# A change to a kernel

A Trainium2 kernel in raw Bass. Each change is traced through the code before it is run; then its result is given, and at the end why.

## The inputs

From the reference program:

~~~python
D_MODEL = 1024
BATCH = 1
SEQ = 256
DEPTH = 4
N_MIXERS = 3
N_GDN = (DEPTH + 2) // 3
N_SB = (DEPTH + 1) // 3
N_DSA = DEPTH // 3
D_FF = 2816
NORM_EPS = 1e-6
ROPE_THETA = 500000.0
Q_BLOCK = 128
GDN_HEADS = 8
GDN_HEAD_DIM = 128
GDN_DIM = GDN_HEADS * GDN_HEAD_DIM
GDN_CONV = 4
GDN_CHUNK = 64
GDN_IN = 4 * GDN_DIM + 2 * GDN_HEADS
SB_HEADS = 8
SB_HEAD_DIM = 128
SB_DIM = SB_HEADS * SB_HEAD_DIM
DSA_HEADS = 8
DSA_Q_RANK = 384
DSA_KV_RANK = 256
DSA_ROPE_DIM = 32
DSA_NOPE_DIM = 96
DSA_QK_DIM = DSA_ROPE_DIM + DSA_NOPE_DIM
DSA_V_DIM = 128
DSA_IDX_HEADS = 8
DSA_IDX_DIM = 64
DSA_TOPK_MAX = 256
DSA_IN = DSA_Q_RANK + DSA_KV_RANK + DSA_ROPE_DIM + DSA_IDX_DIM + DSA_IDX_HEADS
DEPTH_2 = 2
GRID_W = 64
CTX_LEN = 256
N_SUB = 3
NA_HEADS = 8
NA_HEAD_DIM = 64
NA_KH = 8
NA_KW = 16
ML_HEADS = 4
ML_HEAD_DIM = 128
ML_CHUNK = 128
ROPE_THETA_2 = 10000.0
SG_CHUNK = 128
SG_WIDTH = 2048
SG_GROUPS = 8
NA_WIDTH = NA_HEADS * NA_HEAD_DIM
ML_WIDTH = ML_HEADS * ML_HEAD_DIM
def setup_inputs(seed=0):
    out = dict(first_inputs(seed))
    for name, value in second_inputs(seed + 1).items():
        if name != "x":
            out[name + "_2"] = value
    return out
def setup_inputs(seed=0):
    import zlib
    import numpy as np
    out = dict(_drawn_inputs(seed))
    spreads = {}
    factors = {'dsa_cq_norm': 3.309,
     'dsa_ckv_norm': 8.0,
     'dsa_kidx_norm': 3.391,
     'na_rpb_2': 47.613,
     'ml_head_g_2': 8.0,
     'sg_ln_g_2': 8.0,
     'sg_ln_b_2': 40.959,
     'sg_b_s_2': 3.888}
    for name, (base, spread) in spreads.items():
        noise = np.random.default_rng([zlib.crc32(name.encode()), seed]).standard_normal(out[name].shape)
        drawn = base * np.exp(spread * noise) if base else spread * noise
        out[name] = jnp.asarray(drawn.astype(out[name].dtype))
    for name, factor in factors.items():
        out[name] = (out[name] * factor).astype(out[name].dtype)
    return out
~~~

## The kernel

This version passes the check below. Parts that the changes do not touch are left out, as marked.

~~~python
import math
import concourse.bass as bass
from concourse import mybir
from contextlib import ExitStack
FP32 = mybir.dt.float32
FP32R = mybir.dt.float32r
ALU = mybir.AluOpType
ACT = mybir.ActivationFunctionType
AX = mybir.AxisListType
P = 128
D = 1024
KD = D // P
T = 256
TT = T // P
FF = 2816
EPS = 1e-6
CH = 256
NCH = FF // CH
NFT = FF // P
RING = 3
# ... lines 21 to 25 left out
UPB = 3
PB = 512
PLAN = [("ffn", 0), ("gdn", 0), ("ffn", 1), ("ffn", 2), ("sb", 0), ("ffn", 3), ("ffn", 4), ("dsa", 0),
# ... lines 29 to 32 left out
CTX_FFN = 8
NORMS = {"ffn": 1, "gdn": 1, "sb": 1, "dsa": 1, "ctx": 0, "even": 2, "sgu": 1, "final": 0}
def places():
    out, loads, mixer_loads, norms, ffns, updates = [], 0, 0, 0, 0, 0
    for kind, n in PLAN:
        layer = sum(k in ("gdn", "sb", "dsa") for k, _ in PLAN[:len(out)])
        out.append(dict(kind=kind, n=n, load=loads, mixer_load=mixer_loads, norm=norms, layer=layer, ffn=ffns,
                        update=updates))
# ... lines 41 to 46 left out
PLACES = places()
# ... lines 48 to 56 left out
C_IDENT = 0
C_NHALF = 128
C_ONES = 192
# ... lines 60 to 71 left out
NCONST = C_SBNEG + P
# ... lines 73 to 111 left out
def build(nc, A, out):
    ctx = ExitStack()
    def sb(name, shape):
        return ctx.enter_context(nc.sbuf_tensor(name, shape, FP32))
    def sem(name):
        return ctx.enter_context(nc.semaphore(name))
    with ExitStack() as shared:
        hT = shared.enter_context(nc.sbuf_tensor("hT", [P, KD, T], FP32))
        arena = shared.enter_context(nc.sbuf_tensor("arena", [P, ARENA], FP32))
        aT = shared.enter_context(nc.sbuf_tensor("aT", [P, UPB, T], FP32))
    def parts(name, shape):
        return ctx.enter_context(nc.sbuf_tensor(name, shape, FP32R))
# ... lines 124 to 129 left out
        def take(self, *shape):
            n = math.prod(shape)
            ap = both[:, self.at:self.at + n]
            self.at += n
            return ap.rearrange("p (a b) -> p a b", b=shape[1])
    pieces = Pieces()
    h_hi = pieces.take(KD, T)
    pieces.at = PARTS - 2 * GU_SLOTS * GU - 2 * UPB * D - 2 * UPB * T - KD * T
# ... lines 138 to 147 left out
    x_sb = sb("x_sb", [P, TT, D])
# ... lines 149 to 151 left out
    consts = sb("consts", [P, NCONST])
# ... lines 153 to 156 left out
    gain = sb("gain", [P, KD, NGAIN])
    ps = ctx.enter_context(nc.psum_tensor("ps", [P, 8, PB], FP32))
    ident = consts[:, C_IDENT:C_IDENT + P]
# ... lines 160 to 165 left out
    load_done = [sem(f"load_done{i}") for i in range(RING)]
    load_used = sem("load_used")
    x_ready = sem("x_ready")
    sumsq_ready = sem("sumsq_ready")
    rstd_ready = sem("rstd_ready")
# ... lines 171 to 176 stand in the diff
    down_done = sem("down_done")
    tail_done = sem("tail_done")
    row_loaded = sem("row_loaded")
# ... lines 180 to 198 left out
    def wait_loaded(pe, load):
        pe.wait_ge(load_done[load % RING], 48 * (load // RING + 1))
    def wait_slot_free(sp, load):
        before = load - RING
        if before < 0:
            return
        at = [at for at in PLACES if at["load"] <= before and LOADS[at["kind"]]][-1]
# ... lines 206 to 224 left out
    QUARTERS = [(t, h, slice(h * PB, (h + 1) * PB)) for t in range(TT) for h in range(2)]
    NQ = len(QUARTERS)
# ... lines 227 to 230 left out
    def row_load(sp, at):
        kind, n = at["kind"], at["n"]
        if kind == "final":
            src = A["final_g_2"] if n else A["final_norm"]
        elif kind == "ffn":
            src = A["ffn2_norm" if n % 2 else "ffn1_norm"][n // 2]
        else:
            src = A["mix_norm"][at["layer"]]
        sp.dma_start(f_row[:, :], src.partition_broadcast(P)).then_inc(row_loaded, 16)
    def next_row_sp(sp, at):
        n = row_use(at) + 1
        sp.wait_ge(xn_ready, NQ * (at["norm"] + 1))
        row_load(sp, [a for a in PLACES if (a["kind"], a["n"]) == ROWED[n]][0])
    def norm_act(act, at, k=0, src=x_sb):
        n = at["norm"] + k
        for q, (t, h, cols) in enumerate(QUARTERS):
            if src is not x_sb:
                if at["kind"] == "ffn":
                    act.wait_ge(ctx_loaded, 16)
                    act.wait_ge(x_ready, NQ * at["update"])
                else:
                    act.wait_ge(ctx_ready, q + 1)
                    if at["update"]:
                        act.wait_ge(x_ready, NQ * at["update"])
            elif at["update"]:
                act.wait_ge(x_ready, NQ * (at["update"] - 1) + q + 1)
            else:
                act.wait_ge(x_loaded, 16)
            if n:
                act.wait_ge(turned, NQ * n)
            if at["kind"] == "ffn" and at["n"] == CTX_FFN + 1:
                act.wait_ge(ctx_ready, NQ)
# ... lines 263 to 267 left out
    def norm_pool(pool, at, k=0):
        for t in range(TT):
            pool.wait_ge(sumsq_ready, NQ * (at["norm"] + k) + 2 * t + 2)
# ... lines 271 to 273 left out
            nc.gpsimd.tensor_tensor(r, r, consts[:, C_NHALF:C_NHALF + 1], ALU.pow).then_inc(rstd_ready, 1)
    def scale_dve(q, src, row=False):
        t, h, cols = QUARTERS[q]
        if row:
            ins = nc.vector.scalar_tensor_tensor(out=xn[:, t, cols], in0=src[:, t, cols], scalar=rstd[:, t:t + 1],
                                                 in1=f_row[:, cols], op0=ALU.mult, op1=ALU.mult)
        else:
            ins = nc.vector.tensor_scalar(xn[:, t, cols], src[:, t, cols], rstd[:, t:t + 1], None, ALU.mult)
        ins.then_inc(xn_ready, 1)
    def norm_row_dve(dve, at):
        dve.wait_ge(row_loaded, 16 * (row_use(at) + 1))
        for t in range(TT):
# ... lines 286 to 310 stand in the diff
                eng.wait_ge(turned, NQ * at["norm"] + q + 1)
                dst = hT[:, 4 * h:4 * h + 4, t * P:(t + 1) * P]
                if half:
                    nc.vector.tensor_copy(dst, turned_ps(q)).then_inc(hT_ready, 1)
                else:
                    nc.scalar.activation(dst, turned_ps(q), ACT.Copy).then_inc(hT_ready, 1)
    def norm_pe(pe, at, k=0):
        n = at["norm"] + k
        for q, (t, h, _) in enumerate(QUARTERS):
            pe.wait_ge(xn_ready, NQ * n + q + 1)
            for c in range(4):
# ... lines 322 to 327 stand in the diff
            gu, down = (A["ffn2_w_gu"], A["ffn2_w_down"]) if second else (A["ffn1_w_gu"], A["ffn1_w_down"])
            return gu[i], down[i]
        l, j = {8: (0, 0), 9: (0, 0), 10: (0, 1), 11: (1, 0), 12: (1, 1)}[n]
        return A["ffn_w_in_2"][l, j], A["ffn_w_out_2"][l, j]
    def ffn_sp(sp, at):
# ... lines 333 to 335 left out
        def load(first, it=None):
            g = at["load"] + first
            s = g % RING
            if it is None:
                wait_slot_free(sp, g)
                col, chunk = first * CH, first
            else:
                sp.wait_ge(down_lower, NFT * at["ffn"] + 2 * (first - RING + 1) + it * (2 * RING))
                col, chunk = first * CH + it * (RING * CH), it * RING + first
            for side in range(2):
                sp.dma_start(part(g, side).rearrange("p (k f) -> p k f", k=KD),
                             gu_v[:, :, bass.ds(col + side * FF, CH)]).then_inc(load_done[s], 16)
# ... lines 348 to 373 left out
    def gu_upper_act(act, at, j, it=None):
        g, f = at["load"] + j // 2, NFT * at["ffn"] + j
        if j % 2 == 0:
            act.wait_ge(load_done[g % RING], count(48 * (g // RING + 1), it, 48))
        if f >= GU_SLOTS:
            act.wait_ge(up_done, count(f - GU_SLOTS + 1, it, 2 * RING))
        nc.scalar.activation(blocks(gu_hi[:, f % GU_SLOTS, :]), gu_raw(g, j), ACT.Copy).then_inc(gu_upper, 1)
    def down_upper_act(act, at, j, it=None):
        g, f = at["load"] + j // 2, NFT * at["ffn"] + j
        if f >= UPB:
            act.wait_ge(down_done, count(f - UPB + 1, it, 2 * RING))
        nc.scalar.activation(down_hi[:, f % UPB, :], down_raw(g, j), ACT.Copy).then_inc(down_upper, 1)
    def gu_lower_dve(dve, at, j, it=None):
        g, f = at["load"] + j // 2, NFT * at["ffn"] + j
        dve.wait_ge(gu_upper, count(f + 1, it, 2 * RING))
        nc.vector.tensor_tensor(blocks(gu_lo[:, f % GU_SLOTS, :]), gu_raw(g, j), blocks(gu_hi[:, f % GU_SLOTS, :]),
                                ALU.subtract).then_inc(gu_lower, 1)
    def down_lower_dve(dve, at, j, it=None):
        g, f = at["load"] + j // 2, NFT * at["ffn"] + j
        dve.wait_ge(down_upper, count(f + 1, it, 2 * RING))
# ... lines 394 to 397 left out
    def split_first_act(act, at):
        last = last_step(at)
# ... lines 400 to 406 stand in the diff
        elif last is not None and last["kind"] == "ctx":
            act.wait_ge(mod_ready, 1)
# ... lines 409 to 414 left out
                gu_lower_dve(dve, at, j)
    def ffn_pe(pe, at):
# ... lines 417 to 422 stand in the diff
            f = f0 + i
            pe.wait_ge(gu_lower, count(f + 1, it, step))
# ... lines 425 to 427 left out
            for side in range(2):
                dst = ps[:, 4 + i % UPB, side * T:(side + 1) * T]
                for k in range(KD):
                    m = side * KD + k
                    if i == 0 and side == 0 and k % 4 == 0:
                        pe.wait_ge(h_split, NQ * at["ffn"] + NQ - 1 + k // 4)
                    nc.tensor.matmul(dst, w_u[:, m, :], h_hi[:, k, :], start=(k == 0), stop=False)
                    nc.tensor.matmul(dst, w_u[:, m, :], h_lo[:, k, :], start=False, stop=False)
                    ins = nc.tensor.matmul(dst, w_l[:, m, :], h_hi[:, k, :], start=False, stop=(k == KD - 1))
            ins.then_inc(up_done, 1)
        def down(i, it=None, first=False):
# ... lines 439 to 445 left out
        def quarter(i, w_u, w_l, q, first, last):
            t, h, cols = QUARTERS[q]
            tokens, dst = slice(t * P, (t + 1) * P), ps[:, q, :]
# ... lines 449 to 466 left out
        for q in range(NQ):
# ... lines 468 to 473 left out
            if q < NQ - 1:
# ... lines 475 to 477 left out
    def ffn_act(act, at):
        split_first_act(act, at)
        norm_act(act, at, src=x_ctx if at["n"] == CTX_FFN else x_sb)
# ... lines 481 to 488 stand in the diff
        def tile(i, it):
            act.wait_ge(up_done, count(f0 + i + 1, it, 2 * RING))
            if f0 + i >= UPB:
                act.wait_ge(act_done, count(f0 + i - UPB + 1, it, 2 * RING))
            nc.scalar.activation(silu[:, i % UPB, :], ps[:, 4 + i % UPB, 0:T], ACT.Silu).then_inc(silu_done, 1)
            if i == 0 and it is None and at["n"] >= 8:
                gate_act(act, at)
        ffn_tiles(act, at, tile, gu_upper_act, down_upper_act)
    def ffn_tiles(eng, at, tile, gu_split, down_split, more=None):
        end = NFT + GU_SLOTS * is_ffn(next_step(at))
        def both(i, it=None):
            if it is None and i >= NFT - 2:
# ... lines 501 to 506 left out
            if it is not None or i + GU_SLOTS < end:
# ... lines 508 to 511 left out
        with eng.Fori(0, ITERS - 1) as it:
            for u in range(2 * RING):
                both(2 * PEEL + u, it)
                if more is not None:
                    more(eng, at, u, it)
        for u in range(2 * RING):
# ... lines 518 to 523 stand in the diff
            split_first_dve(dve, at)
# ... lines 525 to 533 stand in the diff
            nc.vector.tensor_tensor(h_lo[part_], turned_ps(q), h_hi[part_], ALU.subtract).then_inc(h_split, 1)
        def tile(i, it):
            a, f, step = silu[:, i % UPB, :], f0 + i, 2 * RING
# ... lines 537 to 558 left out
    def add_to_x(dve, done, dst, factor, row=None, signal=None):
        for q, (t, h, cols) in enumerate(QUARTERS):
            dve.wait_ge(*done[q])
            src = ps[:, q, :]
            if row is not None:
                dve_steps.done(dve, nc.vector.tensor_tensor(xn[:, t, cols], src, row[:, cols], ALU.mult))
                src = xn[:, t, cols]
            nc.vector.scalar_tensor_tensor(out=dst[:, t, cols], in0=src, scalar=factor, in1=dst[:, t, cols],
                                           op0=ALU.mult, op1=ALU.add).then_inc(signal or x_ready, 1)
    GH = 8
# ... lines 569 to 573 left out
        def take(self, *shape):
            n = 1
            for s in shape:
                n *= s
            ap = arena[:, self.at:self.at + n]
            self.at += n
            assert self.at <= ARENA
            if len(shape) == 2:
                ap = ap.rearrange("p (a b) -> p a b", b=shape[1])
            if len(shape) == 3:
                ap = ap.rearrange("p (a b c) -> p a b c", b=shape[1], c=shape[2])
            return ap
    MIXERS = [a for a in PLACES if a["kind"] in ("gdn", "sb", "dsa", "even", "sgu")]
    MIX_IN = {"gdn": 4, "sb": GH, "dsa": GH, "even": 4, "sgu": 0}
    def mix_in_before(at):
        return sum(MIX_IN[a["kind"]] for a in MIXERS[:MIXERS.index(at)])
    def w_out_sp(sp, at, first, w, tiles=KD, per_load=4):
        w_v = w.rearrange("(k p) d -> p k d", p=P)
        for n in range(tiles // per_load):
            g = at["load"] + first + n
            wait_slot_free(sp, g)
            for m, (a, b) in enumerate(((0, 1), (1, 2), (2, per_load))):
                sp.dma_start(slot(g)[:, a * D:b * D].rearrange("p (k d) -> p k d", d=D),
                             w_v[:, per_load * n + a:per_load * n + b, :]).then_inc(load_done[g % RING], 16)
    def w_out_pe(pe, at, first, lhs, tiles=KD, per_load=4):
        if lhs is hT:
            pe.wait_ge(mix_in_ready, mix_in_before(at) + MIX_IN[at["kind"]])
        def matmul(k, q):
            t, h, _ = QUARTERS[q]
            g = at["load"] + first + k // per_load
            col = (k % per_load) * D + h * PB
            return nc.tensor.matmul(ps[:, q, :], lhs[:, k, t * P:(t + 1) * P], slot(g)[:, col:col + PB],
                                    start=(k == 0), stop=(k == tiles - 1), skip_group_check=True)
# ... lines 607 to 613 left out
        wait_loaded(pe, at["load"] + first + tiles // per_load - 1)
        for q in range(NQ):
            for k in range(tiles - per_load, tiles):
                ins = matmul(k, q)
            ins.then_inc(mix_out_done if q < NQ - 1 else load_used, 1)
# ... lines 619 to 621 left out
        before = (NQ - 1) * MIXERS.index(at)
# ... lines 623 to 625 left out
    def bc_mid(ap, n):
        return ap[:, None, :].to_broadcast([P, n, ap.shape[1]])
    def col(name, n=P):
        return consts[:, name:name + n]
    NQKV, LEVELS = 24, 7
    HG = 2
    GW = 4 * P
    car = Carve()
# ... lines 634 to 697 left out
    SCHED = [(t, step - LAG * t) for step in range(LEVELS + LAG) for t in range(TT) if 0 <= step - LAG * t < LEVELS]
# ... lines 699 to 701 left out
    MERGES = [(t, lv) for t, lv in SCHED if lv]
    def at_merge(j, t, lv, hg):
        return len(MERGES) * HG * j + MERGES.index((t, lv)) * HG + hg + 1
    def gdn_sp_(sp, at):
# ... lines 706 to 709 left out
        for n in range(4):
            g = at["load"] + n
            wait_slot_free(sp, g)
            for m in range(3):
                cols(g, m, (3 * n + m) * CH).then_inc(load_done[g % RING], 16)
        g = at["load"] + 4
        wait_slot_free(sp, g)
        for m in range(3):
            cols(g, m, 3 * D + m * CH).then_inc(load_done[g % RING], 16)
        g = at["load"] + 5
        wait_slot_free(sp, g)
        cols(g, 0, 3 * D + 3 * CH).then_inc(load_done[g % RING], 16)
        cols(g, 1, 4 * D, 16).then_inc(load_done[g % RING], 32)
        w_out_sp(sp, at, 6, A["gdn_w_out"][at["n"]])
        next_row_sp(sp, at)
    def gdn_pe(pe, at):
        j = at["n"]
        norm_pe(pe, at)
        pe.wait_ge(hT_ready, h_before(at) + NQ)
# ... lines 729 to 797 left out
        nc.tensor.matmul(ps[:, 7, 80:88], col(C_ONES), g_g[:, 0:8], start=True, stop=True).then_inc(gdn_gates, 1)
# ... lines 799 to 820 left out
        def wide_level(t, lv):
            now = SCHED.index((t, lv))
            last = SCHED[now - 1] if now else None
# ... lines 824 to 836 left out
        def merge(t, lv):
            last = MERGES.index((t, lv)) - 1
# ... lines 839 to 854 left out
        def solve(t, hg):
            bank = 6 if t == 0 else 4
# ... lines 857 to 983 left out
        act_steps.done(act, nc.scalar.activation(g_t2, g_t1, ACT.Exp, scale=-1.0))
        nc.scalar.activation(g_A, g_rows[:, j, 8:16], ACT.Exp)
        nc.scalar.activation(g_t1, g_t2, ACT.Ln, bias=1.0).then_inc(gdn_gates, 1)
# ... lines 987 to 1018 left out
        for q, (t, h, _) in enumerate(QUARTERS):
# ... lines 1020 to 1181 left out
    car = Carve()
# ... lines 1183 to 1320 left out
    QR, KVR, RD, IDX, IH = 384, 256, 32, 64, 8
# ... lines 1322 to 1324 left out
    car = Carve()
# ... lines 1326 to 1337 left out
    car = Carve()
    d_s = car.take(3, SC)
    d_pT = car.take(3, SC)
    car = Carve()
# ... lines 1342 to 1397 left out
    def dsa_pe(pe, at):
# ... lines 1399 to 1477 left out
        for i in range(GH + 2):
# ... lines 1479 to 1493 left out
            if i >= 2:
                h = i - 2
                bank, pT = ps[:, 4 + h % 2, :], d_pT[:, h % 3, :]
# ... lines 1497 to 1503 left out
    def dsa_act(act, at):
# ... lines 1505 to 1544 left out
        for n in range(8):
            t, half = n // 2 % 2, n % 2
            act.wait_ge(dsa_qTps, n + 1)
            rows, dst = (IDX, d_qiT) if n < 4 else (P, d_qT)
            nc.scalar.activation(dst[0:rows, 4 * half:4 * half + 4, t * P:(t + 1) * P],
                                 ps[0:rows, n % 4, :].rearrange("p (h c) -> p h c", c=P), ACT.Copy,
                                 scale=1.0 if n < 4 else float(P) ** -0.5).then_inc(dsa_qT, 1)
# ... lines 1552 to 1583 left out
    def dsa_dve(dve, at):
# ... lines 1585 to 1612 left out
        for t in range(TT):
# ... lines 1614 to 1617 left out
            for half in range(2):
                q = ps[:, 2 * t + half, :].rearrange("p (h c) -> p h c", c=P)
                dst = d_q[:, t, half * PB:(half + 1) * PB].rearrange("p (h c) -> p h c", c=P)
# ... lines 1621 to 1623 left out
            dst = d_qi[:, t, :].rearrange("p (h c) -> p h c", c=IDX)
# ... lines 1625 to 1680 left out
    def dsa_pool(pool, at):
# ... lines 1682 to 1686 left out
        nc.gpsimd.tensor_tensor(d_ss, d_ss, consts[:, C_NHALF:C_NHALF + 6], ALU.pow).then_inc(dsa_rs, 1)
# ... lines 1688 to 1691 left out
    MC = 2 * P
# ... lines 1693 to 1695 left out
    x_ctx = arena[:, 0:TT * D].rearrange("p (t d) -> p t d", t=TT)
# ... lines 1697 to 1702 left out
    amp = sb("amp", [P, 8, KD])
# ... lines 1704 to 1714 left out
    GATES = {("ffn", 8): (0, 0, 1, 0.5), ("ffn", 9): (0, 0, 0, 0.5), ("even", 0): (0, 1, 0, 1.0),
# ... lines 1716 to 1719 left out
    def mod_cols(layer, vector, cond):
        return mod[:, layer, vector * KD:(vector + 1) * KD, cond]
    def gate_pe(pe, at):
        layer, j, cond, _ = GATES[at["kind"], at["n"]]
# ... lines 1724 to 1730 left out
    def gate_act(act, at):
        n = gate_use(at)
        act.wait_ge(gate_ps, n + 1)
        nc.scalar.activation(gate_row[:, :], ps[:, 0:2, :].rearrange("p a b -> p (a b)"), ACT.Copy,
                             scale=GATES[at["kind"], at["n"]][3]).then_inc(gate_ready, 1)
    def mod_pool(pool, at):
# ... lines 1737 to 1740 left out
        def load_a(first, it=None):
            col = (6 * f + 2 * first) * P if it is None else it * MC + (6 * f + 2 * first) * P
            pool.dma_start(m_w[0], w[0][:, :, bass.ds(col, MC)]).then_inc(m_loaded[0], 32)
        def load_b(first, it=None):
            col = (9 * f + 3 * first) * P if it is None else it * (3 * P) + (9 * f + 3 * first) * P
            pool.dma_start(m_w[1], w[1][:, :, bass.ds(col, MC)]).then_inc(m_loaded[1], 16)
# ... lines 1747 to 1751 left out
        if at["update"]:
            pool.wait_ge(x_ready, NQ * at["update"])
# ... lines 1754 to 1756 left out
        pool.wait_ge(h_split, NQ * (f + 1))
# ... lines 1758 to 1769 left out
        for n, (chunk, cond, at_u) in enumerate(M_PIECES):
# ... lines 1771 to 1787 left out
    def mod_pe(pe, at, u, it):
        for n, (chunk, cond, at_u) in enumerate(M_PIECES):
# ... lines 1790 to 1792 left out
            to = {"a": [it * 2 + 6 * cond, it * 2 + (6 * cond + 1)], "b": [it * 3 + 15, it * 3 + 16],
# ... lines 1794 to 1798 left out
    def mod_dve(dve, at):
# ... lines 1800 to 1804 left out
        if f == 7:
            for n in range(8):
                l, j, cond = (n // 3, n % 3, 0) if n < 6 else (0, n - 6, 1)
# ... lines 1808 to 1813 left out
    def ctx_sp(sp, at):
        sp.wait_ge(m_sum, 2 + 8 * M_FFN)
        sp.dma_start(x_ctx, A["ctx_2"][0].rearrange("(t p) d -> p t d", p=P)).then_inc(ctx_loaded, 16)
    def ctx_pe(pe, at):
        pe.wait_ge(mod_ready, 1)
    def final_sp(sp, at):
        if at["n"]:
            for t in range(TT):
                sp.wait_ge(x_ready, NQ * at["update"] + 2 * t + 2)
                sp.dma_start(out[0, t * P:(t + 1) * P, :], x_sb[:, t, :]).then_inc(out_done, 16)
    def final_act(act, at):
        for t in range(TT):
            act.wait_ge(x_ready, NQ * (at["update"] - 1) + 2 * t + 2)
            nc.scalar.activation(xn[:, t, :], x_sb[:, t, :], ACT.Square, accum_out=sumsq[:, t:t + 1])\
# ... lines 1828 to 1832 left out
    def final_dve(dve, at):
        dve.wait_ge(row_loaded, 16 * (row_use(at) + 1))
        for t in range(TT):
            dve.wait_ge(fin_rs, TT * at["n"] + t + 1)
            nc.vector.scalar_tensor_tensor(out=x_sb[:, t, :], in0=x_sb[:, t, :], scalar=rstd[:, t:t + 1], in1=f_row[:, :],
                                           op0=ALU.mult, op1=ALU.mult).then_inc(x_ready, 2)
    def nothing(eng, at):
        pass
# ... lines 1841 to 1857 stand in the diff
    sgu_mix = sem("sgu_mix")
    sgu_y = sem("sgu_y")
    SGU = [("v", 8 + q, t) for q in range(8) for t in range(TT)] + [("u", q, i) for q in range(8) for i in range(2)]
    def sgu_sp(sp, at):
        sp.wait_ge(x_ready, NQ * at["update"])
# ... lines 1863 to 1891 stand in the diff
            if n >= 4:
                pe.wait_ge(sgu_s, n - 3)
            w = part(g, n // 2 % 3).rearrange("p (k c) -> p k c", k=KD)
            for k in range(KD):
                if side == "v":
                    ins = nc.tensor.matmul(ps[:, n % 4, 0:CH], hT[:, k, i * P:(i + 1) * P], w[:, k, :],
                                           start=(k == 0), stop=(k == KD - 1))
                else:
                    ins = nc.tensor.matmul(ps[:, n % 4, 0:T], w[:, k, i * P:(i + 1) * P], hT[:, k, :],
                                           start=(k == 0), stop=(k == KD - 1))
            ins.then_inc(sgu_ps, 1)
        pe.wait_ge(sgu_cen, 2 + 2 * TT)
        for n in range(SGG):
# ... lines 1905 to 1917 stand in the diff
        w_out_pe(pe, at, 6, sg_u, tiles=SGT)
# ... lines 1919 to 1924 stand in the diff
            if t:
                act.wait_ge(sgu_ss, t)
            nc.scalar.activation(squares(t), sg_v[:, t, :], ACT.Square, accum_out=sg_mean[:, 4 + t:5 + t])\
                .then_inc(sgu_ss, 1)
        for n, (side, q, i) in enumerate(SGU):
            act.wait_ge(sgu_ps, n + 1)
            dst = sg_v[:, i, (q - 8) * CH:(q - 7) * CH] if side == "v" else sg_u[:, 2 * q + i, :]
            nc.scalar.activation(dst, ps[:, n % 4, 0:CH], ACT.Gelu_apprx_tanh).then_inc(sgu_s, 1)
            if n in (20, 24):
                square((n - 20) // 4)
    def squares(t):
# ... lines 1936 to 1944 stand in the diff
        for t in range(TT):
            step(dve, nc.vector.tensor_reduce(sg_mean[:, t:t + 1], sg_v[:, t, :], AX.X, ALU.add))
            step(dve, nc.vector.tensor_scalar(sg_mean[:, 2 + t:3 + t], sg_mean[:, t:t + 1], 1.0 / SGW, None, ALU.mult))
            nc.vector.tensor_scalar(sg_v[:, t, :], sg_v[:, t, :], sg_mean[:, 2 + t:3 + t], None,
                                    ALU.subtract).then_inc(sgu_cen, 1)
# ... lines 1950 to 1961 stand in the diff
                .then_inc(sgu_y, 1)
# ... lines 1963 to 1968 stand in the diff
            inv_sqrt(pool, v, v, 1.0 / SGW, EPS).then_inc(sgu_rs, 1)
    NH, NDH, GRID = 8, 64, 64
    MH, MW = 4, P
    MX = MW + 1
    car = Carve()
# ... lines 1974 to 1987 left out
    car = Carve()
# ... lines 1989 to 2013 left out
    rpb_copies = nc.dram_tensor("rpb_copies", (GRID, math.prod(A["na_rpb_2"].shape)), FP32, kind="Internal").ap()
# ... lines 2015 to 2044 left out
    def even_products():
        made = []
        def add(q, side):
# ... lines 2048 to 2052 left out
            for i in range(2):
                cols = slice(c * CH, (c + 1) * CH)
                tile = 2 * side + i
                if name == "qa":
                    to = (e_qaT[:, 2 * c + i, :], ACT.Copy, float(NDH) ** -0.5)
                elif name == "ka":
                    to = (e_kaT[:, 2 * c + i, side * T:(side + 1) * T], ACT.Copy, 1.0)
                elif name == "va":
                    to = (e_va[:, tile, cols], ACT.Copy, 1.0)
                elif name == "qb":
                    to = (e_qb[:, i, cols], ACT.Copy, 1.0)
                elif name == "kb":
                    to = (e_kb[:, tile, cols], ACT.Copy, float(MW) ** -0.5)
                elif name == "vb":
                    to = (e_vb[:, tile, 2 * c:2 * c + 2, 0:MW], ACT.Copy, 1.0)
                else:
                    to = (e_ob[:, i, cols], ACT.Exp, -1.0)
# ... lines 2070 to 2082 left out
    def even_sp(sp, at):
        final = [a for a in PLACES if a["kind"] == "final"][0]
        sp.wait_ge(x_ready, NQ * (final["update"] + 1))
        row_load(sp, PLACES[-1])
        w = A["mix_w_in_2"][0].rearrange("(k p) c -> p k c", p=P)
        for n in range(5):
            g = at["load"] + n
            wait_slot_free(sp, g)
            for m in range(3):
                q = EVEN_LOADS[n][m]
                width = CH if q < 14 else 16
                sp.dma_start(part(g, m)[:, 0:KD * width].rearrange("p (k c) -> p k c", k=KD),
                             w[:, :, q * CH:q * CH + width]).then_inc(load_done[g % RING], 16)
        w_out_sp(sp, at, 5, A["mix_w_out_2"][0])
    def even_pool(pool, at):
# ... lines 2098 to 2105 left out
        for h in range(NH):
# ... lines 2107 to 2113 left out
            for i in range(4):
                dst = e_bias[(i % 2) * GRID:(i % 2 + 1) * GRID, h % 2, i // 2, :].rearrange("p (a c) -> p a c", a=4)
                src = bass.AP(tensor=rpb_copies.tensor,
                              offset=(h * rel_rows + rel_rows // 2 - i) * rel_cols + rel_cols // 2,
                              ap=[[size - 1, GRID], [rel_cols, 4], [1, GRID]])
                pool.dma_start(dst, src).then_inc(even_bias[h % 2], 16)
    def even_pe(pe, at):
# ... lines 2121 to 2127 stand in the diff
            if n == min(i for i, p in enumerate(EVEN) if EVEN_AT[p[0]][0] == load):
                wait_loaded(pe, at["load"] + load)
            if n >= 2:
                pe.wait_ge(even_s, n - 1)
            h = e_hx if side else hT
# ... lines 2133 to 2142 left out
        def to_columns(n):
            src, t = ((e_qb, 0), (e_qb, 1), (e_kb, 0), (e_kb, 1))[n]
# ... lines 2145 to 2195 left out
        def turn_weights(n):
            pe.wait_ge(ml_w, 2 * n + 2)
            for h in range(MH):
                ins = nc.tensor.transpose(ps[:, 2, h * P:(h + 1) * P], e_rm[:, n % 2, h * P:(h + 1) * P], ident)
            ins.then_inc(ml_R, 1)
        def weighted(n):
# ... lines 2202 to 2204 left out
            for h in range(MH):
                ins = nc.tensor.matmul(ps[:, 6 + h // 2, (h % 2) * MX:(h % 2 + 1) * MX],
                                       e_sT[:, n % 2, h * P:(h + 1) * P], e_vb[:, tile, h, 0:MX], start=True, stop=True)
# ... lines 2208 to 2214 stand in the diff
            if n == 14:
                to_columns(0)
                to_columns(1)
# ... lines 2218 to 2283 left out
                turn_out(i // 11)
        pe.wait_ge(even_y, units)
        w_out_pe(pe, at, 5, hT)
# ... lines 2287 to 2292 stand in the diff
            act.wait_ge(ml_T, n + 1)
            nc.scalar.activation((e_qT if n < 2 else e_kT)[:, :, (n % 2) * P:(n % 2 + 1) * P],
                                 ps[:, 4 + n, :].rearrange("p (h c) -> p h c", c=P), ACT.Copy).then_inc(ml_Ts, 1)
        def weights(n):
# ... lines 2297 to 2299 left out
            nc.scalar.activation(e_em[:, 4 * d:4 * d + 4], e_em[:, 4 * d:4 * d + 4], ACT.Exp, scale=-1.0)
# ... lines 2301 to 2304 left out
        for n, (q, _, _, _, dst, func, factor) in enumerate(EVEN):
            width = CH if q < 14 else 16
            act.wait_ge(even_ps, n + 1)
            src = ps[:, n % 2, 0:width]
            if len(dst.shape) == 3:
                src = src.rearrange("p (h c) -> p h c", h=2)
            nc.scalar.activation(dst, src, func, scale=factor).then_inc(even_s, 1)
            if n == 13:
# ... lines 2313 to 2315 left out
                nc.scalar.activation(e_gl, e_gl, ACT.Ln, bias=1.0).then_inc(ml_exps, 1)
# ... lines 2317 to 2328 left out
        for u in range(units + 4):
            if u < units:
# ... lines 2331 to 2333 left out
                nc.scalar.activation(e_p[:, u % 2, :], ps[:, u % 3, :], ACT.Exp, bias=e_nm[:, u % 2:u % 2 + 1],
# ... lines 2335 to 2341 left out
            if u >= 4:
                v = u - 4
                h, t = divmod(v, 2)
                rows = slice((h % 2) * NDH, (h % 2 + 1) * NDH)
                act.wait_ge(even_o, v + 1)
                nc.scalar.activation(hT[rows, h // 2, t * P:(t + 1) * P], ps[rows, 5 + v % 2, 0:P], ACT.Copy)\
# ... lines 2348 to 2354 stand in the diff
        dve.wait_ge(even_s, GATES_1)
        nc.vector.tensor_tensor(e_ga.rearrange("p (t c) -> p t c", t=4), e_g, bc_mid(e_gb[:, :], 4),
                                ALU.add).then_inc(ml_gates, 1)
        def turn_pairs(n):
            src, t = ((e_qb, 0), (e_qb, 1), (e_kb, 0), (e_kb, 1))[n]
            v = src[:, t, :].rearrange("p (h c two) -> p h c two", h=MH, two=2)
# ... lines 2361 to 2364 left out
            rotate(dve, step, x1, x2, x1, x2, col(C_AXIAL + P * t, 64), col(C_AXIAL + P * t + 64, 64), e_rot, fin)
# ... lines 2366 to 2491 left out
        for u in range(units + 1):
# ... lines 2493 to 2515 left out
                readout_columns(0)
            if u == 12:
# ... lines 2518 to 2525 stand in the diff
            "sgu": sgu_act, "final": final_act}
    DVES = {"ffn": ffn_dve, "gdn": gdn_dve, "sb": sb_dve, "dsa": dsa_dve, "ctx": nothing, "even": even_dve,
            "sgu": sgu_dve, "final": final_dve}
    PES = {"ffn": ffn_pe, "gdn": gdn_pe, "sb": sb_pe, "dsa": dsa_pe, "ctx": ctx_pe, "even": even_pe,
           "sgu": sgu_pe, "final": nothing}
    POOLS = {"ffn": ffn_pool, "gdn": gdn_pool, "sb": norm_pool, "dsa": dsa_pool, "ctx": nothing,
             "even": even_pool, "sgu": sgu_pool, "final": final_pool}
    with nc.Block() as block:
        @block.sync
        def _(sp):
            sp.dma_start(consts[:, :], A["consts"]).then_inc(consts_loaded, 16)
            sp.dma_start(x_sb[:, :, :], A["x"][0].rearrange("(t p) d -> p t d", p=P)).then_inc(x_loaded, 16)
# ... lines 2538 to 2565 left out
        def _(act):
# ... lines 2567 to 2571 left out
        def _(dve):
# ... lines 2573 to 2585 left out
        def _(pool):
# ... lines 2587 to 2590 left out
        def _(pe):
# ... lines 2592 to 2608 left out
def kernel(**inputs):
# ... lines 2610 to 2614 left out
    arrays, A = {}, {}
    given = {name: inputs[name] for name in INPUTS}
    given["consts"] = constants(_np)
    for name, a in given.items():
        a = _np.ascontiguousarray(a)
        arrays[f"in_{name}"] = a
        A[name] = nc.dram_tensor(f"in_{name}", a.shape, _mybir.dt.from_np(a.dtype), kind="ExternalInput").ap()
# ... lines 2622 to 2625 left out
~~~

## The check

Each version is built for the chip and then run in the instruction-level simulator with its race detector on. The run must end, and the outputs must be finite and agree with the reference within bounds. A version can fail by a data race, a semaphore race, a deadlock, NaN or inf, wrong values, a read of memory that it has not written, or a refusal by the build. The simulator fills memory that was never written with NaN and refuses most reads of bytes that still belong to an earlier tile.

## Change 1, to the kernel above

~~~diff
--- before.py
+++ after.py
@@ -171,6 +171,7 @@
     xn_ready = sem("xn_ready")
     turned = sem("turned")
     hT_ready = sem("hT_ready")
+    h_shifted = sem("h_shifted")
     up_done = sem("up_done")
     silu_done = sem("silu_done")
     act_done = sem("act_done")
@@ -286,25 +287,36 @@
             dve.wait_ge(rstd_ready, TT * at["norm"] + t + 1)
             for h in range(2):
                 scale_dve(2 * t + h, x_sb, row=True)
+    HT = {"ffn": 2, "gdn": NQ, "sb": NQ, "dsa": NQ, "ctx": 0, "even": 2 + NQ, "sgu": 2, "final": 0}
     def h_before(at):
-        return NQ * sum(NORMS[a["kind"]] for a in PLACES[:PLACES.index(at)] if not (a["kind"] == "ffn" and a["n"] < 8))
+        return sum(HT[a["kind"]] for a in PLACES[:PLACES.index(at)] if not (a["kind"] == "ffn" and a["n"] < 8))
+    def shifted_before(at):
+        return 2 * sum((a["kind"], a["n"]) in GATES for a in PLACES[:PLACES.index(at)])
     def turned_ps(q):
         return ps[:, 4 + q, :].rearrange("p (k c) -> p k c", c=P)
-    def norm_modulate_dve(dve, at, scale, shift, k=0, src=x_sb, dst=None):
+    def modulated(q, c, scale, shift, dst):
+        t, h, _ = QUARTERS[q]
+        i = 4 * h + c
+        to = turned_ps(q)[:, c, :] if dst is None else dst[:, i, t * P:(t + 1) * P]
+        return to, turned_ps(q)[:, c, :], scale[:, i:i + 1], shift[:, i:i + 1]
+    def norm_modulate_dve(dve, at, scale, shift, k=0, src=x_sb, dst=None, quarters=(0, 1, 2, 3)):
         n = at["norm"] + k
         for t in range(TT):
             dve.wait_ge(rstd_ready, TT * n + t + 1)
             for h in range(2):
                 scale_dve(2 * t + h, src)
-            for h in range(2):
-                q = 2 * t + h
-                dve.wait_ge(turned, NQ * n + q + 1)
-                for c in range(4):
-                    i = 4 * h + c
-                    to = turned_ps(q)[:, c, :] if dst is None else dst[:, i, t * P:(t + 1) * P]
-                    ins = nc.vector.tensor_scalar(to, turned_ps(q)[:, c, :], scale[:, i:i + 1], shift[:, i:i + 1],
-                                                  ALU.mult, ALU.add)
-                ins.then_inc(hT_ready, 1)
+        for q in quarters:
+            dve.wait_ge(turned, NQ * n + q + 1)
+            for c in range(4):
+                to, block_, a, b = modulated(q, c, scale, shift, dst)
+                ins = nc.vector.tensor_scalar(to, block_, a, b, ALU.mult, ALU.add)
+            ins.then_inc(hT_ready, 1)
+    def quarter_modulate_act(act, at, q, scale, shift, dst=None):
+        act.wait_ge(turned, NQ * at["norm"] + q + 1)
+        for c in range(4):
+            to, block_, a, b = modulated(q, c, scale, shift, dst)
+            ins = nc.scalar.activation(to, block_, ACT.Identity, bias=b, scale=a)
+        ins.then_inc(h_shifted, 1)
     def norm_copy(eng, at, half):
         for q, (t, h, _) in enumerate(QUARTERS):
             if h == half:
@@ -322,6 +334,11 @@
                 col = (4 * h + c) * P
                 ins = nc.tensor.transpose(ps[:, 4 + q, c * P:(c + 1) * P], xn[:, t, col:col + P], ident)
             ins.then_inc(turned, 1)
+            if q == 1:
+                spin(pe, 7)
+    def spin(pe, bank):
+        for c in range(8):
+            nc.tensor.matmul(ps[:, bank, (c % 4) * P:(c % 4 + 1) * P], ident, col(C_ONES), start=True, stop=True)
     def ffn_weights(n):
         if n < 8:
             i, second = divmod(n, 2)
@@ -400,7 +417,9 @@
         if is_ffn(last):
             return
         if last in MIXERS:
-            if MIX_IN[last["kind"]]:
+            if last["kind"] == "sgu":
+                act.wait_ge(sgu_mix, 2 + SGG)
+            elif MIX_IN[last["kind"]]:
                 act.wait_ge(mix_in_ready, mix_in_before(last) + MIX_IN[last["kind"]])
             else:
                 act.wait_ge(load_used, at["mixer_load"])
@@ -417,6 +436,8 @@
         norm_pe(pe, at)
         if at["n"] >= 8:
             gate_pe(pe, at)
+        else:
+            spin(pe, 0)
         f0 = NFT * at["ffn"]
         step = 2 * RING
         def up(i, it=None):
@@ -481,8 +502,11 @@
         for q, (t, h, _) in enumerate(QUARTERS):
             if at["n"] < 8:
                 act.wait_ge(turned, NQ * at["norm"] + q + 1)
+            elif h == 0:
+                quarter_modulate_act(act, at, q + 1, *ffn_modulation(at))
+                act.wait_ge(hT_ready, h_before(at) + t + 1)
             else:
-                act.wait_ge(hT_ready, h_before(at) + q + 1)
+                act.wait_ge(h_shifted, shifted_before(at) + t + 1)
             nc.scalar.activation(h_hi[:, 4 * h:4 * h + 4, t * P:(t + 1) * P], turned_ps(q), ACT.Copy)\
                 .then_inc(h_upper, 1)
         f0 = NFT * at["ffn"]
@@ -518,6 +542,9 @@
             both(NFT - 2 * RING + u)
             if more is not None:
                 more(eng, at, u, ITERS - 1)
+    def ffn_modulation(at):
+        layer, j, cond, _ = GATES["ffn", at["n"]]
+        return amp[:, 3 * layer + j + 6 * cond, :], mod_cols(layer, 3 * j, cond)
     def ffn_dve(dve, at):
         n, f0 = at["n"], NFT * at["ffn"]
         if not (last_step(at) in MIXERS):
@@ -525,9 +552,7 @@
         if n < 8:
             norm_row_dve(dve, at)
         else:
-            layer, j, cond, _ = GATES["ffn", n]
-            norm_modulate_dve(dve, at, amp[:, 3 * layer + j + 6 * cond, :], mod_cols(layer, 3 * j, cond),
-                              src=x_ctx if cond else x_sb)
+            norm_modulate_dve(dve, at, *ffn_modulation(at), src=x_ctx if n == CTX_FFN else x_sb, quarters=(0, 2))
         for q, (t, h, _) in enumerate(QUARTERS):
             dve.wait_ge(h_upper, NQ * at["ffn"] + q + 1)
             part_ = (slice(None), slice(4 * h, 4 * h + 4), slice(t * P, (t + 1) * P))
@@ -1841,17 +1866,16 @@
     SGW, SGT, SGG = 2048, 16, 8
     car = Carve()
     sg_v = car.take(TT, SGW)
-    sg_u = car.take(SGT, T)
     sg_lng = car.take(SGW)
     sg_lnb = car.take(SGW)
     sg_ws = car.take(SGG, P)
     sg_wsT = car.take(SGG, P)
     sg_bs = car.take(SGG, P)
+    sg_u = car.take(SGT, T)
     sg_mean = sb("sg_mean", [P, 6])
     sgu_loaded = sem("sgu_loaded")
     sgu_ps = sem("sgu_ps")
     sgu_s = sem("sgu_s")
-    sgu_wps = sem("sgu_wps")
     sgu_cen = sem("sgu_cen")
     sgu_ss = sem("sgu_ss")
     sgu_rs = sem("sgu_rs")
@@ -1863,29 +1887,32 @@
         sp.dma_start(sg_lng, A["sg_ln_g_2"][0].partition_broadcast(P)).then_inc(sgu_loaded, 16)
         sp.dma_start(sg_lnb, A["sg_ln_b_2"][0].partition_broadcast(P)).then_inc(sgu_loaded, 16)
         sp.dma_start(sg_ws, A["sg_w_s_2"][0].rearrange("g t s -> t g s")).then_inc(sgu_loaded, 16)
+        sp.wait_ge(sgu_rs, 1)
         sp.dma_start(sg_bs[0:1, :, :], A["sg_b_s_2"]).then_inc(sgu_loaded, 16)
-    def sgu_weights_sp(sp, at):
+    def sgu_weights_sp(sp, at, loads):
         w = A["sg_w_in_2"][0].rearrange("(k p) c -> p k c", p=P)
         chunks = [8 + q for q in range(8)] + list(range(8))
-        for n in range(6):
+        for n in loads:
             g = at["load"] + n
             wait_slot_free(sp, g)
             here = chunks[3 * n:3 * n + 3]
             for m, q in enumerate(here):
                 sp.dma_start(part(g, m).rearrange("p (k c) -> p k c", k=KD), w[:, :, q * CH:(q + 1) * CH])\
                     .then_inc(load_done[g % RING], 48 // len(here))
-        w_out_sp(sp, at, 6, A["sg_w_out_2"][0], tiles=SGT)
     def sgu_pe(pe, at):
-        pe.wait_ge(sgu_loaded, 64)
         norm_pe(pe, at)
         gate_pe(pe, at)
         gate_wait_pe(pe, at)
-        pe.wait_ge(hT_ready, h_before(at) + NQ)
-        for h in range(2):
-            for c in range(4):
-                ins = nc.tensor.transpose(ps[:, 4 + h, c * P:(c + 1) * P], sg_ws[:, 4 * h + c, :], ident)
-            ins.then_inc(sgu_wps, 1)
         for n, (side, q, i) in enumerate(SGU):
+            if n < TT:
+                pe.wait_ge(hT_ready, h_before(at) + n + 1)
+                pe.wait_ge(h_shifted, shifted_before(at) + n + 1)
+            if n == 16:
+                pe.wait_ge(sgu_loaded, 64)
+                for h in range(2):
+                    for c in range(4):
+                        ins = nc.tensor.transpose(ps[:, 4 + h, c * P:(c + 1) * P], sg_ws[:, 4 * h + c, :], ident)
+                    ins.then_inc(sgu_mix, 1)
             g = at["load"] + n // 6
             if n % 6 == 0:
                 wait_loaded(pe, g)
@@ -1905,13 +1932,13 @@
             bank = ps[:, 4 + n % 4, :]
             if n >= 4:
                 pe.wait_ge(sgu_y, n - 3)
+            nc.tensor.matmul(bank.rearrange("p (m c) -> p m c", c=P), col(C_ONES), bc_mid(sg_bs[:, n, :], 4),
+                             start=True, stop=False, skip_group_check=True)
             for i in range(2):
                 for t in range(TT):
                     o = bank[:, (2 * i + t) * P:(2 * i + t + 1) * P]
-                    nc.tensor.matmul(o, sg_v[:, t, (2 * n + i) * P:(2 * n + i + 1) * P], sg_wsT[:, n, :],
-                                     start=True, stop=False)
-                    ins = nc.tensor.matmul(o, consts[0:1, C_ONES:C_ONES + P], sg_bs[0:1, n, :],
-                                           start=False, stop=True)
+                    ins = nc.tensor.matmul(o, sg_v[:, t, (2 * n + i) * P:(2 * n + i + 1) * P], sg_wsT[:, n, :],
+                                           start=False, stop=(i == 1 and t == TT - 1), skip_group_check=True)
             ins.then_inc(sgu_mix, 1)
         pe.wait_ge(sgu_s, len(SGU))
         pe.wait_ge(sgu_y, SGG)
@@ -1919,6 +1946,8 @@
     def sgu_act(act, at):
         table("gelu_apprx_tanh_and_others")
         norm_act(act, at)
+        for q in (1, 3):
+            quarter_modulate_act(act, at, q, amp[:, 4, :], mod_cols(1, 3, 0), hT)
         gate_act(act, at)
         def square(t):
             act.wait_ge(sgu_cen, 2 + t + 1)
@@ -1936,9 +1965,9 @@
         return xn[:, :, :].rearrange("p t d -> p (t d)")
     def sgu_dve(dve, at):
         step = dve_steps.done
-        norm_modulate_dve(dve, at, amp[:, 4, :], mod_cols(1, 3, 0), dst=hT)
+        norm_modulate_dve(dve, at, amp[:, 4, :], mod_cols(1, 3, 0), dst=hT, quarters=(0, 2))
         for h in range(2):
-            dve.wait_ge(sgu_wps, h + 1)
+            dve.wait_ge(sgu_mix, h + 1)
             nc.vector.tensor_copy(sg_wsT[:, 4 * h:4 * h + 4, :], ps[:, 4 + h, :].rearrange("p (g c) -> p g c", c=P))\
                 .then_inc(sgu_cen, 1)
         dve.wait_ge(sgu_s, 16)
@@ -1950,12 +1979,12 @@
         dve.wait_ge(sgu_loaded, 64)
         for t in range(TT):
             v = sg_v[:, t, :]
-            dve.wait_ge(sgu_rs, t + 1)
+            dve.wait_ge(sgu_rs, t + 2)
             step(dve, nc.vector.scalar_tensor_tensor(out=v, in0=v, scalar=sg_mean[:, 4 + t:5 + t], in1=sg_lng,
                                                      op0=ALU.mult, op1=ALU.mult))
             nc.vector.tensor_tensor(v, v, sg_lnb, ALU.add).then_inc(sgu_cen, 1)
         for n in range(SGG):
-            dve.wait_ge(sgu_mix, n + 1)
+            dve.wait_ge(sgu_mix, 2 + n + 1)
             dve.wait_ge(sgu_s, 16 + 2 * n + 2)
             u = sg_u[:, 2 * n:2 * n + 2, :]
             nc.vector.tensor_tensor(u, u, ps[:, 4 + n % 4, :].rearrange("p (c i) -> p c i", c=2), ALU.mult)\
@@ -1963,6 +1992,7 @@
         add_to_x(dve, w_out_done(dve, at), x_sb, 1.0, gate_row)
     def sgu_pool(pool, at):
         norm_pool(pool, at)
+        nc.gpsimd.memset(sg_bs, 0.0).then_inc(sgu_rs, 1)
         for t in range(TT):
             pool.wait_ge(sgu_ss, t + 1)
             v = sg_mean[:, 4 + t:5 + t]
@@ -2121,7 +2151,8 @@
         norm_pe(pe, at, 0)
         gate_pe(pe, at)
         gate_wait_pe(pe, at)
-        pe.wait_ge(hT_ready, h_before(at) + NQ)
+        pe.wait_ge(hT_ready, h_before(at) + TT)
+        pe.wait_ge(h_shifted, shifted_before(at) + TT)
         def product(n):
             q, is_T, side, i = EVEN[n][:4]
             load, m = EVEN_AT[q]
@@ -2208,7 +2239,7 @@
             ins.then_inc(ml_R, 1)
         for n in range(len(EVEN)):
             if n == GATES_1 - 2:
-                pe.wait_ge(hT_ready, h_before(at) + 2 * NQ)
+                pe.wait_ge(hT_ready, h_before(at) + TT + NQ)
             product(n)
             if n == KEYS_0 + 1:
                 norm_pe(pe, at, 1)
@@ -2287,6 +2318,8 @@
     def even_act(act, at):
         table("natural_log_exp_and_others")
         norm_act(act, at, 0)
+        for q in (1, 3):
+            quarter_modulate_act(act, at, q, amp[:, 1, :], mod_cols(0, 3, 0), hT)
         gate_act(act, at)
         norm_act(act, at, 1, src=x_ctx)
         def to_columns(n):
@@ -2348,7 +2381,7 @@
                     .then_inc(even_y, 1)
     def even_dve(dve, at):
         step = dve_steps.done
-        norm_modulate_dve(dve, at, amp[:, 1, :], mod_cols(0, 3, 0), k=0, dst=hT)
+        norm_modulate_dve(dve, at, amp[:, 1, :], mod_cols(0, 3, 0), k=0, dst=hT, quarters=(0, 2))
         norm_modulate_dve(dve, at, amp[:, 7, :], mod_cols(0, 3, 1), k=1, src=x_ctx, dst=e_hx)
         step(dve, nc.vector.memset(e_vb[:, :, :, MW:MX], 1.0))
         dve.wait_ge(rows_loaded, ROWS_DMAS)
@@ -2518,8 +2551,10 @@
                 readout_columns(1)
         add_to_x(dve, w_out_done(dve, at), x_sb, 1.0, gate_row)
     def sgu_all_sp(sp, at):
+        sgu_weights_sp(sp, at, range(RING))
         sgu_sp(sp, at)
-        sgu_weights_sp(sp, at)
+        sgu_weights_sp(sp, at, range(RING, 6))
+        w_out_sp(sp, at, 6, A["sg_w_out_2"][0], tiles=SGT)
     SP = {"ffn": ffn_sp, "gdn": gdn_sp_, "sb": sb_sp, "dsa": dsa_sp, "ctx": ctx_sp, "even": even_sp,
           "sgu": sgu_all_sp, "final": final_sp}
     ACTS = {"ffn": ffn_act, "gdn": gdn_act, "sb": sb_act, "dsa": dsa_act, "ctx": nothing, "even": even_act,
~~~

### Trace

1. The hunks, in order:
   - New semaphore `h_shifted`.
   - `h_before` sums a table `HT`; new `shifted_before`; `norm_modulate_dve` scales all four quarters, then modulates only `quarters`; new `quarter_modulate_act`.
   - `spin` writes bank 7 after quarter 1 of each norm.
   - `split_first_act` after sgu waits `sgu_mix`.
   - `ffn_pe` spins on bank 0 for n < 8.
   - `ffn_act` modulates quarters 1 and 3; `ffn_dve` quarters 0 and 2.
   - `sg_u` moves to the end of its carve; `sgu_wps` goes.
   - SP splits the sgu weight loads and waits `sgu_rs` before the bias DMA.
   - `sgu_pe` turns the weights at n = 16 and puts the bias in by one K=128 matmul.
   - `sgu_act`, `sgu_dve`, `sgu_pool` and the even functions follow with new counts.

2. Counts of `hT_ready`. `norm_copy` gives 4 for gdn, sb, dsa. A modulated norm gives one per entry of `quarters`: 2 for ffn 8 and above, 2 for sgu, 2+4 for even (k=1 keeps all four). `HT` states exactly these, and ffn below 8 is excluded. Every block that calls `quarter_modulate_act` calls it twice, and each also has a key in `GATES`, since `gate_pe` looks it up. `shifted_before` therefore advances by 2 per such block. Even waits +2, then +2+4 before the context products. The counts agree.

3. FFN with n >= 8. ACT at q=0: `quarter_modulate_act(1)` waits `turned` +2, increments `h_shifted`, then waits `hT_ready` +1 and copies bank 4. At q=1 it waits `h_shifted` +1 and copies bank 5. q=2 does quarter 3 with `turned` +4 and `hT_ready` +2; q=3 waits `h_shifted` +2. DVE does banks 4 and 6 while ACT does 5 and 7, and the subtract waits `h_upper` q+1. Can two engines meet in one bank? Each hand-over of a bank crosses one of these waits, so no. PE's four transposes need only `xn_ready`, which DVE now raises before any modulation, so no cycle appears.

4. Operands. `activation(..., ACT.Identity, bias=b, scale=a)` takes [P,1] SBUF pointers and fp32 PSUM in and out; the Trainium skill's ScalarE page allows per-partition scale and bias, and counts identity among the cheap functions held by every table set. Are `amp` and `mod` ready for ACT? For ffn 8, `split_first_act` has `act.wait_ge(mod_ready, 1)`, reached through the ctx step. The increment's line is left out; later blocks follow on the same queue.

5. `spin(pe, 7)` runs after quarter 1's transposes. Who could still read bank 7? The wait is `xn_ready` NQ*n+2, which needs `rstd_ready` for t=0, hence ACT's squares of this norm, hence ACT past its earlier reads, and DVE past its own. For even k=1 the last reader may be ACT's quarter 3 of k=0; PE already waited `h_shifted` +2. Quarter 3's transpose follows on the same queue, and MATMULs complete in program order. Each spin matmul has start and stop set, and `col(C_ONES)` and `ident` are loaded constants. Closed.

6. `spin(pe, 0)` follows `norm_pe`, so all four `xn_ready` have come, and DVE passed the earlier `add_to_x` that reads banks 0 to 3. The down products come later on PE. Nothing reads the spin's values.

7. Even. ACT modulates quarters 1 and 3 into hT before `gate_act`; PE's `gate_wait_pe` and both new waits precede the products. ACT's `norm_act(1)` waits `turned` for norm 0, which PE has raised without needing anything later. DVE at k=1 scales both t before modulating; xn's earlier readers, the norm 0 transposes, precede that `turned` wait. No cycle.

8. sgu bias. Could the Pool memset of `sg_bs` hit bytes of the earlier FFN? It follows `norm_pool`, which needs all `sumsq_ready`, which need all `x_ready`, which follow the last down matmuls. SP waits `sgu_rs` 1, writes row 0, and PE waits `sgu_loaded` 64, which is all four DMAs. Can another increment meet `sgu_rs` 1? The inv_sqrt ones need `sgu_ss`, thus `sgu_cen` 3, thus the transposes behind `sgu_loaded` 64: ordered. DVE waits t+2, right for one extra increment.

9. sgu order on SP: loads 0 to 2, constants, the `sgu_rs` wait, loads 3 to 5, `w_out`. PE n=0..17 use loads 0 to 2, and the 64 wait stands at n=16, so no load that waits behind SP's pause is needed earlier. The early loads are guarded by `wait_slot_free`; its counting lines are partly left out, but it takes the earlier owner from `PLACES`.

10. sgu products. n=0 reads tokens 0..127, quarters 0 and 1, waits +1 and +1; n=1 waits +2 and +2; later ones inherit. At n=16 transposes fill banks 4 and 5, whose readers (DVE q0, ACT q1) are past; `sgu_mix` becomes 1, 2. DVE copies, `sgu_cen` 2, then waits `sgu_s` 16. The squares at 20 and 24 wait `sgu_cen` 3 and 4, which need ACT only to n=15. PE's 2+2*TT = 6 still matches.

11. Mix values. Bias matmul: ones[128,128] against `sg_bs` with row 0 the bias and 127 zero rows, broadcast to 4x128 = 512 fp32, one bank. Its start clears the bank's bits and sets every column's; the eight-slice question is only four, each with start=False, so each adds onto the bias, as the Trainium skill's PSUM page states for set bits. DVE's `2 + n + 1` reads after group n; bank 4 is reused at n=4 behind `sgu_y` 1. Before n=0, banks 4 and 5 were copied out, covered by `sgu_cen`. Values equal the earlier ones.

12. `split_first_act` after sgu: ACT may write `gu_hi` once `sgu_mix` is 10, while `sg_u` lives. Carve: v 4096, lng and lnb 4096, ws, wsT, bs 3072, so `sg_u` is 11264..15360 in the arena. All arena tenants below it are finished at 10. Does `gu_hi` reach `sg_u`? `GU_SLOTS`, `PARTS` and the take order are left out; the `pieces.at` sum lists the GU pieces first, which places them low. The printed lines show no overlap. DVE's `gu_lo` comes behind `gu_upper`, so behind ACT's `sgu_mix` wait too.

13. Forecast: no printed line fails. The riskiest new access is the early `gu_hi` write against a live `sg_u`, answered by `act.wait_ge(sgu_mix, 2 + SGG)` with `sg_u` moved last; next is the bank 7 spin, closed by the `xn_ready` wait. A pass is expected.

Verdict before the run: it passes the check (chance of passing: 84 in 100).

### Result

The version passed the check.

## Why change 1 passed

A near version failed with a semaphore race:

~~~text
SemaphoreRace: DVE (I-10307) increments semaphore 115:hT_ready from 18 to 19 and is not ordered after Activation (I-3924)'s wait for it >= 18, which can be met by Activation (I-3922) (incremented it to 18) and also by this update: on hardware the wait may pass after either.
~~~

From that version to this one (the hunks that bear on the fault; 8 others are left out):

~~~diff
--- before.py
+++ after.py
@@ -172,4 +172,5 @@
     turned = sem("turned")
     hT_ready = sem("hT_ready")
+    h_shifted = sem("h_shifted")
     up_done = sem("up_done")
     silu_done = sem("silu_done")
@@ -287,6 +288,9 @@
             for h in range(2):
                 scale_dve(2 * t + h, x_sb, row=True)
+    HT = {"ffn": 2, "gdn": NQ, "sb": NQ, "dsa": NQ, "ctx": 0, "even": 2 + NQ, "sgu": 2, "final": 0}
     def h_before(at):
-        return NQ * sum(NORMS[a["kind"]] for a in PLACES[:PLACES.index(at)] if not (a["kind"] == "ffn" and a["n"] < 8))
+        return sum(HT[a["kind"]] for a in PLACES[:PLACES.index(at)] if not (a["kind"] == "ffn" and a["n"] < 8))
+    def shifted_before(at):
+        return 2 * sum((a["kind"], a["n"]) in GATES for a in PLACES[:PLACES.index(at)])
     def turned_ps(q):
         return ps[:, 4 + q, :].rearrange("p (k c) -> p k c", c=P)
@@ -313,5 +317,5 @@
             to, block_, a, b = modulated(q, c, scale, shift, dst)
             ins = nc.scalar.activation(to, block_, ACT.Identity, bias=b, scale=a)
-        ins.then_inc(hT_ready, 1)
+        ins.then_inc(h_shifted, 1)
     def norm_copy(eng, at, half):
         for q, (t, h, _) in enumerate(QUARTERS):
@@ -501,5 +505,7 @@
             elif h == 0:
                 quarter_modulate_act(act, at, q + 1, *ffn_modulation(at))
-                act.wait_ge(hT_ready, h_before(at) + q + 2)
+                act.wait_ge(hT_ready, h_before(at) + t + 1)
+            else:
+                act.wait_ge(h_shifted, shifted_before(at) + t + 1)
             nc.scalar.activation(h_hi[:, 4 * h:4 * h + 4, t * P:(t + 1) * P], turned_ps(q), ACT.Copy)\
                 .then_inc(h_upper, 1)
~~~

The place most easily broken is the FFN hand-over, where DVE modulates quarters 0 and 2 while ACT modulates 1 and 3.

The near version raised `hT_ready` from both engines, and ACT waited `h_before(at) + q + 2`. The four mixers before the first modulated FFN give 16, so the likely site is `ffn_act` at q=0, waiting for 18. DVE's quarter 0 plus ACT's quarter 1 make 18. So would DVE's quarters 0 and 2, since quarter 2 waits only for `turned` and `rstd_ready`, not for ACT's modulation of quarter 1 or for ACT's wait. The message names that pair: ACT's increment to 18, and a DVE update, 18 to 19, that nothing orders after the wait. Passing that way would not show quarter 1 modulated, and no second wait stood before its copy out of bank 5.

The rule comes from the message: a wait at an intermediate count must not be reachable through a different, unordered increment.

Here `ins.then_inc(h_shifted, 1)` gives ACT its own counter. `act.wait_ge(hT_ready, h_before(at) + t + 1)` counts DVE's quarters, and `act.wait_ge(h_shifted, shifted_before(at) + t + 1)` counts ACT's. In that stretch each has one producer, raising it in queue order. `HT` and `shifted_before` keep the bases exact. What the chip would do is not run.

The trace in hindsight. The forecast was right. Step 3 decided it, by following banks 4 to 7 through `h_shifted` and `hT_ready`; step 2 supplied the totals, 2 for a modulated FFN or sgu and 6 for even, which recount correctly. Neither says why two counters are needed: a partial wait on one shared counter could be met by DVE's quarter 2. Step 8 asked that question of `sgu_rs` only.



Step 2 inferred the keys of `GATES`, partly left out. Step 4 left the `mod_ready` increment open, step 9 the body of `wait_slot_free`, and step 12 guessed that the GU pieces lie below `sg_u`. The pass settles these for the simulator.

To carry over. When work signalled by one engine is split over two and a consumer waits for part of it, check for each intermediate count whether another unordered set of increments on that semaphore reaches it; correct totals do not answer this.
